# A change to a kernel

A Trainium2 kernel in raw Bass. Each change is traced through the code before it is run; then its result is given, and at the end why.

## The inputs

From the reference program:

~~~python
D_MODEL = 1024
BATCH = 1
SEQ = 256
DEPTH = 2
CHUNK = 64
N_A_LAYERS = DEPTH // 2
N_B_LAYERS = DEPTH - N_A_LAYERS
MIX_WIDTH = D_MODEL
MEM_TOKENS = 256
MEM_HEADS = 4
MEM_WIDTH = D_MODEL // 4
MEM_HEAD_DIM = MEM_WIDTH // MEM_HEADS
A_WIDTH = MIX_WIDTH - MEM_WIDTH
A_HEADS = 4
A_HEAD_DIM = A_WIDTH // A_HEADS
A_CONV = 4
B_HEAD_DIM = 64
B_HEADS = A_WIDTH // B_HEAD_DIM
B_WIDTH = B_HEADS * B_HEAD_DIM
BAND_CHUNKS = 9
BAND = BAND_CHUNKS * CHUNK
KV_PAD = BAND - CHUNK
MAX_REL = 128
REL_SIZE = MAX_REL + CHUNK
D_FF = ((8 * D_MODEL // 3 + 127) // 128) * 128
FFN_CONV = 3
A_IN = 4 * A_WIDTH + 2 * A_HEADS + MEM_WIDTH
B_IN = B_WIDTH + MEM_WIDTH
EPS = 1e-6
GRID_W = 64
CTX_LEN = 256
NA_HEADS = 8
NA_HEAD_DIM = 64
NA_WIDTH = NA_HEADS * NA_HEAD_DIM
NA_KH = 8
NA_KW = 16
HG_HEADS = 4
HG_KEY_DIM = 128
HG_VAL_DIM = 128
HG_KEY = HG_HEADS * HG_KEY_DIM
HG_VAL = HG_HEADS * HG_VAL_DIM
HG_CHUNK = 32
D_FF_2 = 2816
CONV_W = 3
N_EVEN = (DEPTH + 1) // 2
N_ODD = DEPTH // 2
def setup_inputs(seed=0):
    out = dict(first_inputs(seed))
    for name, value in second_inputs(seed + 1).items():
        if name != "x":
            out[name + "_2"] = value
    return out
def setup_inputs(seed=0):
    import zlib
    import numpy as np
    out = dict(_drawn_inputs(seed))
    spreads = {}
    factors = {'a_conv_b': 6.293,
     'ffn_conv_b': 3.687,
     'norm_mix_w_2': 4.556,
     'norm_ffn_w_2': 5.873,
     'na_rpb_2': 8.0,
     'hg_lb_logits_2': 8.0,
     'hg_norm_w_2': 8.0,
     'od_conv_b_2': 64.0,
     'ffn_conv_b_2': 8.0,
     'final_norm_w_2': 8.228}
    for name, (base, spread) in spreads.items():
        noise = np.random.default_rng([zlib.crc32(name.encode()), seed]).standard_normal(out[name].shape)
        drawn = base * np.exp(spread * noise) if base else spread * noise
        out[name] = __import__('jax').numpy.asarray(drawn.astype(out[name].dtype))
    for name, factor in factors.items():
        out[name] = (out[name] * factor).astype(out[name].dtype)
    return out
~~~

## The kernel

This version passes the check below. Parts that the changes do not touch are left out, as marked.

~~~python
import concourse.bass as bass
from concourse import mybir
from contextlib import ExitStack
FP = mybir.dt.float32
FR = mybir.dt.float32r
U32 = mybir.dt.uint32
ACT = mybir.ActivationFunctionType
ALU = mybir.AluOpType
AXX = mybir.AxisListType.X
P = 128
D = 1024
KB = D // P
T = 256
# ... lines 14 to 22 left out
HGH = 4
# ... lines 24 to 29 left out
def beside(order, prefix):
    out = []
    for n, name in enumerate(order):
        if name == "ada":
            out.append((f"{prefix}{order[:n].count(name)}", 1, "ada", None))
            if order[:n].count(name) == 7:
                out.append(("b_out1", 1, "fm", "mix"))
        elif name not in ("b_out0", "b_out1", "-") and name not in order[:n]:
            kind = "tm" if name[:-1] in ("kv_v", "a_v") else "fm"
            out.append((name, 1, kind, "lat2" if name.startswith("b_q") else "lat"))
            if name == "b_q2":
                out.append(("b_out0", 1, "fm", "mix"))
    return out
STREAM = [
    ("mk0", 1, "fm", "ctx"), ("mv0", 1, "tm", "ctx"),
    ("a_qm", 1, "fm", "lat"), *beside(A_BESIDE, None), ("a_qk", 4, "fm", "lat"), ("a_o", 3, "fm", "lat"),
    ("ada_a", 6, "ada", None), ("mk1", 1, "fm", "ctx"), ("ada_a", 2, "ada", None), ("mv1", 1, "tm", "ctx"), ("a_out", 4, "fm", "mix"), ("ffn0", 3 * NI, "ffn", "lat"),
    ("kv_k0", 1, "fm", "lat"), ("b_qm", 1, "fm", "lat2"), *beside(B_BESIDE, "ada_b"),
    ("b_out2", 2, "fm", "mix"), ("ffn1", 3 * NI, "ffn", "lat"),
# ... lines 49 to 58 left out
    ("e_out", 4, "fm", "mix"), ("ffn2", 2, "ffn", "lat"), ("ada_f2", 4, "ada", None), ("ffn2", 3 * NI - 2, "ffn", "lat"),
    ("o_b", 2, "fm", "lat"), ("ada_o", 4, "ada", None), ("o_b", 2, "fm", "lat"),
    ("o_cu", 8, "fm", "lat"), ("o_out", 4, "fm", "mix"),
# ... lines 62 to 65 left out
        self.unit, self.kind, self.half, self.src = unit, kind, half, src
        self.number, self.banked, self.filled = number, banked, filled
def plan():
    jobs, unit, number, banked, last, ada, seen, split = {}, 0, 0, 0, [], {}, 0, [0]
# ... lines 70 to 85 left out
JOBS, NU, LAST, ADA, SPLIT = plan()
# ... lines 87 to 104 left out
def pieces_beside(order, prefix):
    out = {}
    for n, name in enumerate(order):
        if name == "ada":
            out[n] = ("ada", f"{prefix}{order[:n].count(name)}")
        elif name in ("b_out0", "b_out1"):
            j, again = JOBS[name][0], order[:n].count(name)
            out[n] = ("part", (j, OUT_PARTS[again], not again, JOBS["b_out1"][0].unit + 1))
        elif name != "-":
# ... lines 114 to 119 stand in the diff
for _n, _w in [("mix_g", 16), ("ffn_g", 16), ("kv_g", 8), ("fin_g", 8), ("mix_w2", 16), ("ffn_w2", 16),
               ("fin_w2", 8), ("a_conv", 60), ("a_head", 6), ("ffn_conv", 4 * NI * 8), ("od_conv", 32),
               ("ada_b", 96), ("hg_lb", 16), ("hg_w", 4), ("cc", 16), ("gate_b", 8)]:
    VECS[_n] = (_at, _w)
    _at += _w
# ... lines 125 to 132 left out
def build(nc, io, out):
    JN = JOBS
    with ExitStack() as ctx:
        def sb(name, shape, dt=FP):
# ... lines 137 to 147 left out
        mix_hi = sb("mix_hi", [P, KB, T], FR)
        mix_lo = sb("mix_lo", [P, KB, T], FR)
# ... lines 150 to 234 left out
        hg = area(7168, HGH, T)
# ... lines 236 to 262 left out
        def psum(name):
            return ctx.enter_context(nc.psum_tensor(name, [P, 512], FP))
        L = [psum("L0"), psum("L1")]
        Dn = [psum(f"D{i}") for i in range(4)]
        M0 = psum("M0")
        N0 = psum("N0")
        ident = cn("ident")
        m_rows = M0[:, T:512]
        ada_row = sb("ada_row", [P, T])
        m_cols = M0[:, 0:192].rearrange("p (a b) -> p a b", b=2)
        def tile(h, qb, q, k, w, v, mix, bufs, bias=None, needs=None):
            pr = (h % 2) * 64
            return dict(w=w, pr=pr, qb=qb, mix=mix + h // 2, bias=bias, v=v, p=bufs[0], needs=needs,
                        t=bufs[1], q=q[pr:pr + 64, h // 2, qb * P:qb * P + P], k=k(slice(pr, pr + 64), h // 2, w))
# ... lines 277 to 281 left out
        def memory_tiles(layer, q, bufs, needs):
            return [tile(h, qb, q, lambda p, c, w: mkv[p, layer, 0, c * T:c * T + w], T,
                         [mkv[:, layer, 1, kb * 256 + h * 64:kb * 256 + h * 64 + 64] for kb in range(2)],
                         6, bufs, needs=needs) for h, qb in paired(4)]
        T_A = memory_tiles(0, qm, (a_p, a_t), "a_qm")
        T_B = memory_tiles(1, bqm, (b_p, b_t), "b_qm") + \
            [tile(h, qb, bq, lambda p, c, w: bk[p, c, 0:w], P * (qb + 1),
                  [bv[:, kb, h * 64:h * 64 + 64] for kb in range(qb + 1)], 0, (b_p, b_t),
                  band[:, h, P * qb:P * qb + P * (qb + 1)].unsqueeze(1), f"b_q{h // 4}")
             for h, qb in paired(BH)]
        T_N = [tile(h, qb, nq, lambda p, c, w: nk[c][p, 0:w], 512,
                    [nv[:, kb, h * 64:h * 64 + 64] for kb in range(4)], 0, (n_p, n_t),
                    rpb_and_zeros(h * 6 + 2 - 2 * qb))
               for h, qb in paired(8)]
        shared = JOBS["e_nv1"][0].banked % 2
        T_N[0]["needs"], T_N[3 - shared]["needs"], T_N[2 + shared]["needs"] = "e_nq", "e_nv0", "e_nv1"
        FB = {0: [L[0], L[1], Dn[2], Dn[3]], 1: [N0, Dn[1], L[0], L[1]], 2: [L[0], L[1], N0, L[0]]}
# ... lines 299 to 305 stand in the diff
        ld_first = [sem(f"ld_first{i}") for i in range(3)]
        raw_used = [sem(f"raw_used{i}") for i in range(RING)]
        unit_hi = sem("unit_hi")
        job_done, job_evac = sem("job_done"), sem("job_evac")
        out_done = sem("out_done")
        dve_step, act_step = sem("dve_step"), sem("act_step")
        R = {n: sem(n) for n in (
            "ones_set", "sc_clear", "cc_ready", "rows_clear", "ada_out", "ada_turned", "ctx_hi", "ctx_lo", "piece_hi", "piece_lo", "sq_done", "sq_pair", "sq_six", "ss_done", "rv_done", "rs_done", "t_done",
# ... lines 314 to 316 left out
            "ml_post", "ml_rv", "ml_rs", "ml_h", "mix_hi_done", "mix_lo_done", "ffn_half", "ffn_low", "ffn_free", "ffn_y", "ffn_h", "ffn_act", "hdh_done", "hdl_done", "down_done",
# ... lines 318 to 320 left out
        MIX = {"memA": 2, "ml": 4, "memB": 6, "B": 12, "hg": 16, "na": 20, "od": 24}
# ... lines 322 to 363 left out
        def _(gp):
# ... lines 365 to 386 left out
            gp.wait_ge(R["at_o"], len(T_A) + 8)
# ... lines 388 to 393 left out
            gp.wait_ge(R["mix_lo_done"], MIX["hg"])
            gp.dma_start(nbias, io["nax"]).then_inc(ld["nbias"], 16)
            add_squares(6)
            gp.wait_ge(R["mix_lo_done"], MIX["od"])
# ... lines 398 to 400 left out
        def _(act):
            A = nc.scalar
            made, stats, applied, copied = [0], [0], [0], [0]
            def hi(v):
# ... lines 405 to 407 left out
                A.activation(whi[weight_slot(v)][:], raw[v % RING][:], ACT.Copy).then_inc(unit_hi, 1)
            def rows_out():
                name, j = MODS[copied[0]]
                if copied[0] % 4 == 3:
# ... lines 412 to 414 left out
                    A.activation(ada_row[:], m_rows, ACT.Copy).then_inc(R["ada_out"], 1)
# ... lines 416 to 441 left out
            def apply(shift=None, col=0, before=None):
# ... lines 443 to 446 left out
                for k in range(KB):
                    act.wait_ge(R["t_done"], base + k + 1)
                    dst = h_hi[:, k, col:col + T]
                    if shift is None:
                        A.activation(dst, t[:, k, :], ACT.Copy).then_inc(R["h_hi_done"], 1)
# ... lines 452 to 459 left out
            def attention(tl, t0, g0, banks, beside={}, after={}, extra={}):
                pairs = len(tl) // 2
                SB_, PT_, OB = banks
                for s in range(pairs + 3):
                    if s < pairs:
                        for i in (2 * s, 2 * s + 1):
                            a, g = tl[i], t0 + i
# ... lines 467 to 474 left out
                    for i in (2 * s, 2 * s + 1):
# ... lines 476 to 482 left out
                        elif kind == "part":
# ... lines 484 to 489 left out
                            extra[i]()
                        kind, j = beside.get(i - 2, (None, None))
                        if kind == 1 and j in after:
                            act.wait_ge(job_evac, j.banked + 1)
                            after[j]()
# ... lines 495 to 501 stand in the diff
                        w = a["w"]
                        if g >= 2:
                            act.wait_ge(R["at_o"], g)
                        if w <= T:
                            act.wait_ge(R["at_tp"], g + 2)
                            A.activation(a["t"][:, :, 0:w], Dn[2][:].rearrange("p (a b) -> p a b", b=T)[:, :, 0:w], ACT.Copy) \
                                .then_inc(R["at_pt"], 2)
                        else:
                            for c in range(2):
                                act.wait_ge(R["at_tp"], g + c + 1)
                                A.activation(a["t"][c], PT_[c], ACT.Copy).then_inc(R["at_pt"], 1)
# ... lines 513 to 516 left out
            def ffn(name, f, func, token_rows=False):
                j0, u0 = JOBS[name][0].number, JOBS[name][-1].unit - 3 * NI + 1
                w0 = weight_slot(JOBS[name][0].unit)
                def wh(r, b, turn):
# ... lines 521 to 523 left out
                    A.activation(whi[(w0 + r) % SLOTS][:], raw[v % RING][:], ACT.Copy).then_inc(unit_hi, 1)
                def low(i, r, number):
# ... lines 526 to 531 left out
                    A.activation(f_a[:, r % 2, :], ffn_bank(i, r)[:, 0:T], ACT.Copy).then_inc(R["ffn_low"], 1)
# ... lines 533 to 535 left out
                def hidden(i, down, to=hd_hi[:]):
# ... lines 537 to 539 left out
                    A.activation(to, f_h, ACT.Copy).then_inc(R["hdh_done"], 1)
                def x_rows(n):
                    act.wait_ge(R["xt_turned"], n + 1)
                    A.activation(xt[:, n // 2, 512 * (n % 2):512 * (n % 2) + 512], Dn[n][:], ACT.Copy) \
                        .then_inc(R["xt_copied"], 1)
                def gates(n):
                    act.wait_ge(R["gate_turned"], n + 1)
                    A.activation(gate_wide[:, 512 * n:512 * n + 512], M0[:], ACT.Copy).then_inc(R["gate_copied"], 1)
# ... lines 548 to 593 left out
                hidden(i, None, mix_hi[:, 0:2, :])
# ... lines 595 to 598 left out
            for i in range(4):
                b2, c = slice(2 * i, 2 * i + 2), slice(512 * i, 512 * i + 512)
                act.wait_ge(ld_mem[i], 16)
                A.activation(h_hi[:, b2, T:512], t[:, b2, :], ACT.Copy).then_inc(R["ctx_hi"], 1)
# ... lines 603 to 606 left out
                A.activation(whi[0][:, c], raw[0][:, c], ACT.Copy).then_inc(R["piece_hi"] if i < 3 else unit_hi, 1)
# ... lines 608 to 629 left out
            attention(T_A, 0, 0, NARROW, BESIDE_A,
# ... lines 631 to 648 left out
            for h in range(MH + 1):
# ... lines 650 to 657 left out
                if h:
                    _, _, pr = pieces(h - 1)
# ... lines 660 to 663 left out
                    A.activation(m_sq[pr:pr + 64, 1, :], Dn[2][pr:pr + 64, T:512], ACT.Square) \
# ... lines 665 to 741 left out
            for e in range(2 * HGH + 3):
# ... lines 743 to 748 left out
                if 0 < e <= 2 * HGH:
                    act.wait_ge(R["hg_att"], e)
                    A.activation(s_kt.rearrange("p a b -> p (a b)"), Dn[1][:], ACT.Copy).then_inc(R["hg_kdt"], 1)
# ... lines 752 to 785 left out
                if e >= 2 and e % 2 == 0 and e <= 2 * HGH:
                    h = e // 2 - 1
                    act.wait_ge(R["hg_o"], e)
                    A.activation(hf[1][:, h, 0:T], N0[:, 0:T], ACT.Copy).then_inc(R["hg_sq"], 1)
# ... lines 790 to 804 left out
                if e >= 4 and e % 2 == 0:
                    h = e // 2 - 2
                    act.wait_ge(R["hg_h"], h + 1)
                    A.activation(mix_hi[:, 4 + h, :], hf[0][:, h, T:512], ACT.Copy).then_inc(R["mix_hi_done"], 1)
            jobs("e_nq")
            jobs("e_nv0")
            attention(T_N, len(T_A) + len(T_B), 10, WIDE, BESIDE_N)
            jobs("e_out", lambda n, j: square(x, n))
# ... lines 813 to 829 left out
            def o_round(n):
                act.wait_ge(R["od_h"], n + 1)
                A.activation(mix_hi[:, 2 * n:2 * n + 2, :], ocv, ACT.Copy).then_inc(R["mix_hi_done"], 1)
# ... lines 833 to 859 left out
        def _(dve):
# ... lines 861 to 867 left out
            def lo(v):
                dve.wait_ge(unit_hi, SPLIT[v] + 1)
                w = weight_slot(v)
                V.tensor_tensor(wlo[w][:], raw[v % RING][:], whi[w][:].bitcast(FP), ALU.subtract) \
# ... lines 872 to 877 left out
            def bank(j):
                return L[j.banked % 2]
# ... lines 880 to 888 left out
            def stat(dim=D):
                dve.wait_ge(R["ss_done"], stats[0] + 1)
                stats[0] += 1
                step(V.tensor_scalar(var[:], N0[:, 0:T], 1.0 / dim, EPS, ALU.mult, ALU.add))
                sync()
                V.reciprocal(var[:], var[:]).then_inc(R["rv_done"], 1)
            def apply(g, src=None, dst=None, shift=None, col=0, before=None, to_h=True):
# ... lines 896 to 900 left out
                for k in range(KB + 1):
# ... lines 902 to 904 left out
                    if to_h and k:
                        q = k - 1
                        dve.wait_ge(R["h_hi_done"], rounded[0] + q + 1)
                        a, b = h_lo[:, q, col // T, :], h_hi[:, q, col:col + T].bitcast(FP)
# ... lines 909 to 916 left out
            def rows_lo(g, i, col=0):
                for c in (2 * i, 2 * i + 1):
                    dve.wait_ge(R["h_hi_done"], rounded[0] + c + 1)
                    V.scalar_tensor_tensor(h_lo[:, c, col // T, :], x[:, c, :], g(c), h_hi[:, c, col:col + T].bitcast(FP),
# ... lines 921 to 938 left out
            def attention(tl, t0, g0, mixbase, banks, beside={}, evac=None, after={}):
                pairs = len(tl) // 2
                SB_, PT_, OB = banks
                held = []
                for s in range(pairs + 2):
                    fillers = [(i, *beside.get(i, (None, None))) for i in (2 * s, 2 * s + 1)]
                    if s < pairs:
                        for i in (2 * s, 2 * s + 1):
                            a, g = tl[i], t0 + i
# ... lines 948 to 956 left out
                        for i in (2 * s, 2 * s + 1):
                            a, g = tl[i], t0 + i
# ... lines 959 to 966 left out
                    for i, kind, j in fillers:
                        if kind == "part":
# ... lines 969 to 979 left out
                            dve.wait_ge(job_done, j.number + 1)
                            evac[j](bank(j)).then_inc(job_evac, 1)
                        if i in after:
                            after[i]()
                    if 0 <= s - 2 < pairs and s % 2:
# ... lines 985 to 991 stand in the diff
                    upto(JOBS[name][-1].unit)
                    dve.wait_ge(job_evac, JOBS[name][n].banked + 1)
                    rows_lo(g, n)
                def evac(n, j, b):
                    if gate is None:
                        dst = x[:, 2 * n:2 * n + 2, :]
                        return V.tensor_tensor(dst, dst, pair(b[:]), ALU.add)
                    d = [x[:, 2 * n + c, :] for c in range(2)]
                    step(V.scalar_tensor_tensor(d[0], b[:, 0:T], gate(2 * n), d[0], ALU.mult, ALU.add))
                    return V.scalar_tensor_tensor(d[1], b[:, T:512], gate(2 * n + 1), d[1], ALU.mult, ALU.add)
                jobs(name, evac, {} if g is None else {n: (lambda n=n: rows(n - 1)) for n in range(1, 4)})
                if g is not None:
                    rows(3)
            def ffn(name, f, offsets, gate=None, scaled=True, g=None, early=None, rows=None):
# ... lines 1006 to 1008 left out
                def wl(r, b, turn):
                    v, w = u0 + 3 * (2 + b) + r, (d0 + r) % SLOTS
                    dve.wait_ge(unit_hi, turn * (3 * TURN) + (d0 + 3 * (2 + b) + r + 1))
                    V.tensor_tensor(wlo[w][:], raw[v % RING][:], whi[w][:].bitcast(FP), ALU.subtract) \
# ... lines 1013 to 1049 left out
                def hidden(i, h_=hd_hi[:], l_=hd_lo[:]):
                    dve.wait_ge(R["hdh_done"], i + (f * NI + 1))
                    V.tensor_tensor(l_, f_h, h_.bitcast(FP), ALU.subtract).then_inc(R["hdl_done"], 1)
# ... lines 1053 to 1088 left out
                hidden(i, mix_hi[:, 0:2, :], mix_lo[:, 0:2, :])
# ... lines 1090 to 1094 left out
                for n in range(4):
# ... lines 1096 to 1099 left out
                    if gate is None:
                        dst = x[:, 2 * n:2 * n + 2, :]
                        part = f_y if n % 2 else f_g
                        step(V.tensor_tensor(part, pair(Dn[n][:]), over_rows(rs[:]), ALU.mult))
                        sync()
                        V.tensor_tensor(dst, dst, part, ALU.add).then_inc(R["x_ready"], 1)
# ... lines 1106 to 1122 left out
            for i in range(4):
                b2, c = slice(2 * i, 2 * i + 2), slice(512 * i, 512 * i + 512)
                dve.wait_ge(R["ctx_hi"], i + 1)
                V.tensor_tensor(h_lo[:, b2, 1, :], t[:, b2, :], h_hi[:, b2, T:512].bitcast(FP), ALU.subtract) \
# ... lines 1127 to 1131 left out
                V.tensor_tensor(wlo[0][:, c], raw[0][:, c], whi[0][:, c].bitcast(FP), ALU.subtract) \
                    .then_inc(R["piece_lo"] if i < 3 else raw_used[0], 1)
            made[0] = 1
            V.memset(m_rows, 0.0).then_inc(R["rows_clear"], 1)
# ... lines 1136 to 1151 left out
            def gate_copy():
                dve.wait_ge(R["gate_parts"], 1)
                V.tensor_copy(ada_row[:], m_rows).then_inc(R["gate_copy"], 1)
                for h in range(MH):
                    step(V.tensor_copy(m_sel[0:4, h, :], ident[0:4, h:h + 1].to_broadcast([4, P])))
            def gate_rows():
                dve.wait_ge(R["gate_T"], 1)
                bias = vc("gate_b", 0, 2)[0:4].unsqueeze(2).to_broadcast([4, 2, T])
                step(V.tensor_tensor(g_row[0:4, 0:2, :], M0[0:4, :].rearrange("p (a b) -> p a b", b=T), bias, ALU.add))
# ... lines 1161 to 1177 left out
            def gate_columns():
# ... lines 1179 to 1183 left out
                V.memset(m_rows, 0.0).then_inc(R["rows_clear"], 1)
# ... lines 1185 to 1207 left out
            def numerator(h):
                full, half, pr = pieces(h)
# ... lines 1210 to 1248 left out
            for h in range(MH):
                full, half, pr = pieces(h)
# ... lines 1251 to 1253 left out
            for i in range(2):
                b3 = slice(3 * i, 3 * i + 3)
                dve.wait_ge(R["ml_h"], 4 * i + 4)
                dve.wait_ge(R["mix_hi_done"], MIX["memA"] + i + 1)
                V.tensor_tensor(mix_lo[:, b3, :], m_hm[:, b3, :], mix_hi[:, b3, :].bitcast(FP), ALU.subtract) \
                    .then_inc(R["mix_lo_done"], 1)
# ... lines 1260 to 1311 left out
            def ctx_rows(k):
                if k >= 2:
                    c = k - 2
                    dve.wait_ge(R["h_hi_done"], rounded[0] + c + 1)
                    V.scalar_tensor_tensor(h_lo[:, c, 1, :], ctx_t[c % 2], mod[:, 0, c, 1:2],
                                           h_hi[:, c, T:512].bitcast(FP), ALU.add, ALU.subtract).then_inc(R["h_lo_done"], 1)
# ... lines 1318 to 1343 left out
            step(V.scalar_tensor_tensor(var[:], N0[:, T:512], 1.0 / D, v1, ALU.mult, ALU.add))
# ... lines 1345 to 1425 left out
            for n in range(2):
# ... lines 1427 to 1429 left out
                homes[JOBS[f"e_hg{n}"][0]] = hg[:, 2 * n:2 * n + 2, :]
# ... lines 1431 to 1458 left out
            for i in range(1, passes + 4):
# ... lines 1460 to 1472 left out
                if i >= 5 and i % 2 == 1:
                    h = (i - 5) // 2
                    dve.wait_ge(R["mix_hi_done"], MIX["B"] + h + 1)
                    V.tensor_tensor(mix_lo[:, 4 + h, :], hf[0][:, h, T:512], mix_hi[:, 4 + h, :].bitcast(FP),
                                    ALU.subtract).then_inc(R["mix_lo_done"], 1)
# ... lines 1478 to 1486 left out
                if i >= 4 and i % 2 == 0:
# ... lines 1488 to 1490 left out
                    V.scalar_tensor_tensor(hf[0][:, h, T:512], N0[:, T:512], vc("hg_w", h), hg[:, h, :],
# ... lines 1492 to 1513 left out
            def store_nv(n, j, b):
                return V.tensor_copy(nv[:, 2 * (n % 2):2 * (n % 2) + 2, 256 * (n // 2):256 * (n // 2) + 256], pair(b[:]))
            jobs("e_nv0", store_nv, {1: noise_columns})
            step(V.memset(n_zero, 0.0))
            sync()
# ... lines 1519 to 1524 stand in the diff
            ffn("ffn2", 2, CENTRED3, lambda k: mod[:, 0, 40 + k, 0:1])
            stat()
            apply(lambda k: gain[:, 3, k:k + 1], shift=lambda k: mod[:, 1, k, 0:1])
            jobs("o_b", lambda n, j, b: V.tensor_copy(ogb[:, 2 * n:2 * n + 2, :], pair(b[:])),
                 {2: lambda: modulation(1, 24, 40, 4, [(4, 32, 0, "ffn_w2", KB)])})
# ... lines 1530 to 1533 left out
            def short_conv(n):
                dve.wait_ge(job_evac, JOBS["o_cu"][2 * n + 1].banked + 1)
                at = VECS["od_conv"][0] + 8 * n
                if n:
                    dve.wait_ge(R["mix_lo_done"], MIX["na"] + n)
# ... lines 1539 to 1542 left out
            def short_lo(n):
                dve.wait_ge(R["mix_hi_done"], MIX["na"] + n + 1)
                V.tensor_tensor(mix_lo[:, 2 * n:2 * n + 2, :], ocv, mix_hi[:, 2 * n:2 * n + 2, :].bitcast(FP),
                                ALU.subtract).then_inc(R["mix_lo_done"], 1)
# ... lines 1547 to 1556 left out
            residual("o_out", lambda k: mod[:, 1, 16 + k, 0:1])
# ... lines 1558 to 1592 left out
        def _(pe):
            mm = nc.tensor.matmul
            stats, h_in = [0], [0]
            def mm3(dst, w, h, start, stop):
                for n, (a, b) in enumerate(((0, 0), (0, 1), (1, 0))):
                    ins = mm(dst, w[a], h[b], start=start and n == 0, stop=stop and n == 2, skip_group_check=True)
                return ins
            def row_cols(src, k, c, n):
                if src == "mix":
                    return [q[:, k, c:c + n] for q in (mix_hi, mix_lo)]
                return [h_hi[:, k, c:c + n], h_lo[:, k, :, :] if n > T else h_lo[:, k, c // T, c % T:c % T + n]]
            def job(j, first=False, h_base=None, mixed=None, parts=(0, 1), order=range(KB), mid=None, begin=True, end=True,
# ... lines 1605 to 1607 left out
                c0, cw = {"lat": (0, T), "lat2": (T, T), "mix": (0, T), "ctx": (T, T), "both": (0, 512)}[j.src]
# ... lines 1609 to 1613 left out
                b = L[j.banked % 2]
                halves = (0,) if j.kind == "fm2" else parts
                def product(part, k, start, stop):
                    if j.kind in ("fm", "ffn"):
                        dst = b[:, part * T:part * T + T]
                        W = [q[:, k, part * P:part * P + P] for q in w]
# ... lines 1620 to 1624 left out
                    else:
                        dst = b[:, part * 256:part * 256 + 256]
                        at = (c0 if j.kind == "tm" else j.half * T) + part * P
# ... lines 1628 to 1630 left out
                if first:
                    for n, k in enumerate(order):
                        if h_base is not None:
                            pe.wait_ge(R["h_lo_done"], h_base + k + 1)
                        if mixed is not None:
                            pe.wait_ge(R["mix_lo_done"], mixed(k))
                        if ready is not None:
                            ready(k)
                        for part in halves:
                            ins = product(part, k, begin and n == 0 and part == 0, end and n == len(order) - 1)
                        if mid and n == 5:
                            mid()
                else:
                    for part in halves:
                        for k in range(KB):
                            ins = product(part, k, k == 0, k == KB - 1)
                if 1 in parts and end:
                    ins.then_inc(job_done, 1)
            def jobs(name, fresh=False, after={}, mixed=None, order=range(KB), mid=None, begun={}):
                for n, j in enumerate(JOBS[name]):
                    rest = [k for k in order if k not in begun.get(n, ())]
                    job(j, n in begun or n == 0 and (fresh or mixed is not None), h_in[0] if fresh else None, mixed,
                        order=rest, mid=mid, begin=n not in begun)
# ... lines 1654 to 1657 left out
            def turn(n):
                pe.wait_ge(R["ada_out"], n + 1)
                for c in range(2):
                    ins = mm(m_cols[:, 8 * n + c:8 * n + 8:2, :], ada_row[:, c * P:c * P + P], cn("fold"), start=True, stop=True)
                ins.then_inc(R["ada_turned"], 1)
            def modulate(n, first=False):
# ... lines 1664 to 1667 left out
                for i in range(2):
                    for g in range(4):
                        k = 2 * g + i
                        ins = mm(m_rows[32 * g:32 * g + 8, :], sc[:, k, 6 - 2 * u:14 - 2 * u],
                                 raw[v % RING][:, k * 256:k * 256 + 256], start=i == 0 and u == 0, stop=i == 1 and u == 3)
                ins.then_inc(raw_used[v % RING], 1)
            def sums(i):
                pe.wait_ge(R["sq_done"], 4 * stats[0] + i + 1)
                for k in (2 * i, 2 * i + 1):
                    ins = mm(N0[:, 0:T], ones[:, 0:P], sq[:, k, :], start=k == 0, stop=k == KB - 1)
# ... lines 1678 to 1683 left out
            def last_sums():
                pe.wait_ge(R["sq_six"], SIX.index(stats[0]) + 1)
                mm(N0[:, 0:T], ones[:, 0:P], sq[:, 0, :], start=True, stop=False)
                pe.wait_ge(R["sq_done"], 4 * stats[0] + 4)
                for k in (6, 7):
                    ins = mm(N0[:, 0:T], ones[:, 0:P], sq[:, k, :], start=False, stop=k == 7)
                ins.then_inc(R["ss_done"], 1)
                stats[0] += 1
            def residual(name, mixed, order=range(KB), late=False, begun={}):
                if name == "e_out":
                    pe.wait_ge(R["mix_lo_done"], MIX["na"])
                jobs(name, mixed=mixed, order=order, begun=begun)
                if not late:
                    last_sums()
            def attention(tl, t0, g0, mixbase, banks, beside={}, after={}, mixed=None, lead=False):
                pairs = len(tl) // 2
                SB_, PT_, OB = banks
                if lead:
                    job(beside[0][1], parts=(0,))
                for s in range(pairs + 2):
                    if s < pairs:
                        for i in (2 * s, 2 * s + 1):
                            a, g = tl[i], t0 + i
# ... lines 1707 to 1710 left out
                            mm(SB_[g % len(SB_)][:, 0:a["w"]], a["q"], a["k"], start=True, stop=True) \
                                .then_inc(R["at_sc"], 1)
                    for i in (2 * s, 2 * s + 1)[lead and s == 0:]:
# ... lines 1714 to 1716 left out
                        elif kind == "part":
                            job(j[0], True, None, mixed, order=j[1], begin=j[2], end=False)
                        elif kind is not None:
                            job(j, parts=(kind,))
                        if i in after:
                            after[i]()
                    if 0 <= s - 2 < pairs:
# ... lines 1724 to 1736 stand in the diff
                    if 0 <= s - 1 < pairs:
                        for c, a in enumerate(tl[2 * s - 2:2 * s]):
                            g = t0 + 2 * s - 2 + c
                            pe.wait_ge(R["at_nrm"], g + 1)
                            if g >= 2:
                                pe.wait_ge(R["at_pt"], g - c)
                            for kb in range(a["w"] // P):
                                ins = nc.tensor.transpose(PT_[c][:, kb * P:kb * P + P],
                                                          a["p"][g % 4][:, kb * P:kb * P + P], ident)
                            ins.then_inc(R["at_tp"], 1)
            def boundary_sums(i):
                pe.wait_ge(R["sq_done"], 4 * stats[0] + i + 1)
                for k in (2 * i, 2 * i + 1):
                    mm(N0[:, 0:T], ones[:, 0:P], sq[:, k, :], start=k == 0, stop=k == KB - 1, skip_group_check=True)
                pe.wait_ge(R["sg_done"], 2 * i + 2)
                for k in (2 * i, 2 * i + 1):
                    ins = mm(N0[:, T:512], ones[:, 0:P], sg[:, k, :], start=False, stop=k == KB - 1, skip_group_check=True)
# ... lines 1754 to 1762 left out
            def gate_turns(n):
# ... lines 1764 to 1766 left out
                for k in range(4):
                    ins = mm(M0[:, k * P:k * P + P], mod[:, 1, 40 + 4 * n + k, 0:1].to_broadcast([P, P]), ident,
                             start=True, stop=True)
                ins.then_inc(R["gate_turned"], 1)
            def ffn(name, f, mid=None, behind=sums, token_rows=False, then=None):
# ... lines 1772 to 1774 left out
                def wide(w, bank, part, k):
                    mm(bank[:], w[0][:, k, part * P:part * P + P], h_all[:, k, 0:512],
                       start=k == 0, stop=False, skip_group_check=True)
                def rest(w, bank, part):
                    for k in range(KB):
                        ins = mm(bank[:, T:512], w[1][:, k, part * P:part * P + P], h_hi[:, k, 0:T],
                                 start=False, stop=k == KB - 1, skip_group_check=True)
                    ins.then_inc(job_done if part else R["ffn_half"], 1)
                def weights(slot):
                    return [q[slot][:].rearrange("p (k n) -> p k n", n=256) for q in (whi, wlo)]
                def first_chunk():
# ... lines 1786 to 1788 left out
                    for k in range(KB):
                        pe.wait_ge(R["h_lo_done"], h_in[0] + k + 1)
                        for part in range(2):
                            wide(w, ffn_bank(0, part), part, k)
                        if mid and k == 5:
                            mid()
                    for part in range(2):
                        rest(w, ffn_bank(0, part), part)
                    h_in[0] += KB
                def chunk(unit_used, slot, i, which):
                    pe.wait_ge(*unit_used)
                    w = weights(slot)
                    for part in range(2):
                        r = 2 * which + part
                        if isinstance(i, int) and i == 1 and part == 0 and which == 0:
                            pe.wait_ge(R["rv_done"], stats[0])
                        elif isinstance(i, int) and i == 1 and which:
                            pe.wait_ge(R["ffn_free"], 4 * NI * f + 1 + part)
                        elif not isinstance(i, int) or i > 1:
                            pe.wait_ge(R["ffn_free"], i * 4 + (4 * NI * f + (0, 0, -1, 1)[r]))
                        for k in range(KB):
                            wide(w, ffn_bank(i, r), part, k)
                        rest(w, ffn_bank(i, r), part)
# ... lines 1812 to 1814 left out
                def down(unit_used, slot, i, first=False):
                    pe.wait_ge(*unit_used)
                    pe.wait_ge(R["hdl_done"], i + f * NI)
                    w = [q[slot][:].rearrange("p (k n) -> p k n", n=D) for q in (whi, wlo)]
# ... lines 1819 to 1833 left out
                def last_down():
# ... lines 1835 to 1839 left out
                    if token_rows:
                        for n in range(4):
                            at, c = (n // 2) * P, 512 * (n % 2)
                            for kt in range(2):
                                ins = mm3(Dn[n][:], [q[:, kt, at:at + P] for q in (mix_hi, mix_lo)],
# ... lines 1845 to 1847 left out
                    for c in range(KB):
                        for kt in range(2):
                            ins = mm3(Dn[c // 2][:, (c % 2) * T:(c % 2) * T + T],
                                      [q[:, kt, c * P:c * P + P] for q in w],
                                      [q[:, kt, :] for q in (mix_hi, mix_lo)], False, kt == 1)
# ... lines 1853 to 1895 left out
            def gate_products():
                pe.wait_ge(ld["gate"], 16)
                pe.wait_ge(R["rows_clear"], 1)
                for i in range(2):
                    for g in range(4):
                        ins = mm(m_rows[32 * g:32 * g + 8, :], gw[:, 2 * g + i, :], t[:, 2 * g + i, :],
                                 start=i == 0, stop=i == 1)
                ins.then_inc(R["gate_parts"], 1)
            def gate_fold():
                pe.wait_ge(R["gate_copy"], 1)
                for which in range(2):
                    ins = mm(M0[0:4, which * T:which * T + T], cn("fold")[:, 4 * which:4 * which + 4], ada_row[:],
# ... lines 1908 to 1911 left out
            attention(T_A, 0, 0, 0, NARROW, BESIDE_A, {4: gate_fold}, lead=True)
            jobs("a_qk")
            pe.wait_ge(R["row_ready"], 1)
            for tb in range(2):
                ins = nc.tensor.transpose(M0[:, 4 * tb:4 * tb + 4], g_row[0:4, 0, tb * P:tb * P + P],
# ... lines 1917 to 1919 left out
            def scores(h):
                full, half, pr = pieces(h)
                hp = slice(pr, pr + 64)
                sel = m_sel[0:4, h, :]
                mm(Dn[1][:, 0:T], sel, g_row[0:4, 4, :], start=True, stop=True)
                mm(Dn[1][:, T:512], sel, g_row[0:4, 5, :], start=True, stop=True)
                for sb_, (c, w) in enumerate(((0, T), (T, P))):
                    q0 = T - w
                    mm(Dn[0][:, c:c + w], ak[:, full, sb_ * P:sb_ * P + P], aq[:, full, q0:T],
                       start=True, stop=False)
                    ins = mm(Dn[0][:, c:c + w], ak[hp, half, sb_ * P:sb_ * P + P], aq[hp, half, q0:T],
                             start=False, stop=True)
                ins.then_inc(R["ml_s"], 1)
            def weighted(dst, lhs):
                mm(dst, lhs(0), m_p[:, 0:T], start=True, stop=False)
                return mm(dst[:, P:T], lhs(1), m_p[:, T:T + P], start=False, stop=True)
# ... lines 1936 to 1938 left out
            pe.wait_ge(R["rows_clear"], 2)
            pe.wait_ge(R["mix_lo_done"], MIX["memA"])
            scores(0)
            job(JOBS["a_o"][1])
            for h in range(MH):
                full, half, pr = pieces(h)
                hp = slice(pr, pr + 64)
# ... lines 1946 to 1951 left out
                weighted(Dn[2][hp, T:512], lambda s: av[:, s, half * P + pr:half * P + pr + 64])
# ... lines 1953 to 1956 left out
                mm(N0[:, 0:T], ones[:, 0:P], m_sq[:, 0, :], start=True, stop=False)
                mm(N0[:, 0:T], ones[hp, 0:P], m_sq[hp, 1, :], start=False, stop=True).then_inc(R["ml_ss"], 1)
# ... lines 1959 to 1965 left out
            residual("a_out", lambda k: MIX["memA"] + (k // 3 + 1 if k < 6 else 0), [6, 7, 0, 1, 2, 3, 4, 5], late=True)
# ... lines 1967 to 1970 left out
            for tb in range(2):
                ins = mm(Dn[2][:, tb:tb + 1], rs[0:1, tb * P:tb * P + P], ones[0:1, 0:1], start=True, stop=True)
            ins.then_inc(R["rs_turn"], 1)
            def b_mixed(k):
                return MIX["memB"] + k + 1 if k < 6 else MIX["ml"] + k - 5
            attention(T_B, len(T_A), 2, MIX["ml"], NARROW, BESIDE_B, mixed=b_mixed, lead=True)
            turn(3)
            h_in[0] += KB
            residual("b_out", b_mixed, [6, 7, 0, 1, 2, 3, 4, 5], late=True, begun=B_BEGUN)
            ffn("ffn1", 1, last_sums, behind=boundary_sums)
            def split_entry(ja, jb):
                s = weight_slot(ja.unit)
                w = [r[s][:].rearrange("p (k n) -> p k n", n=256) for r in (whi, wlo)]
                ba, bb = L[ja.banked % 2], L[jb.banked % 2]
# ... lines 1985 to 2008 left out
            def head_turn(h, first):
                pe.wait_ge(R["hg_sc"], 2 * h + 2)
                for tb in range(2):
                    ins = mm(N0[:, T + tb * P:T + tb * P + P], hf[1][:, h, tb * P:tb * P + P], ident,
                             start=first and tb == 0, stop=True, skip_group_check=True)
                ins.then_inc(R["hg_tr"], 1)
            for e in range(2 * HGH):
                h, d = e // 2, e % 2
                pe.wait_ge(R["hg_kd"], e + 1)
                for tb in range(2):
                    mm(Dn[0][:, tb * P:tb * P + P], s_k[d][:, tb * P:tb * P + P], s_q[d][:, tb * P:tb * P + P],
# ... lines 2020 to 2034 left out
                for tb in range(2):
                    mm(Dn[1][:, 0:P], s_kt[:, 2 + tb, :], hv[:, 2 + tb, h * P:h * P + P], start=tb == 0,
                       stop=tb == 1)
                for tb in range(2):
                    ins = mm(Dn[2 + tb][:], s_kt[:, tb, :], s_vb[:, tb, :], start=True, stop=True)
# ... lines 2040 to 2049 left out
                for tb in range(2):
                    mm(N0[:, tb * P:tb * P + P], s_am[d][:, tb * P:tb * P + P], hv[:, tb, h * P:h * P + P],
                       start=d == 0 and tb == 0, stop=False, skip_group_check=True)
                for tb in range(2):
                    for c in range(4):
                        at = (4 * tb + c) * CH
                        ins = mm(N0[c * CH:c * CH + CH, tb * P:tb * P + P], s_q[d][:, at:at + CH], s_st[:, 4 * tb + c, :],
                                 start=False, stop=d == 1, skip_group_check=True)
                ins.then_inc(R["hg_o"], 1)
                if e and H_ADA[e][2] is not None:
                    modulate(H_ADA[e][2])
            job(JOBS["e_nq"][0])
            head_turn(HGH - 1, True)
            job(JOBS["e_nq"][1])
# ... lines 2064 to 2071 stand in the diff
            for n in range(3):
                modulate(ADA["ada_o"] + n)
            jobs("o_b", fresh=True, after={0: lambda: modulate(ADA["ada_o"] + 3), 1: lambda: turn(8)})
            jobs("o_cu")
            residual("o_out", lambda k: MIX["na"] + k // 2 + 1)
# ... lines 2077 to 2081 left out
def kernel(**inputs):
# ... lines 2083 to 2111 left out
    for n in range(3):
        by_name.update({f"kv_k{n}": kv[n], f"kv_v{n}": kv[3 + n], f"b_q{n}": bw[n]})
    bo = units(a["b_w_out"][0])
    by_name.update(b_q2=np.stack([bw[2], bo[0]]), ada7=np.stack([late[7], bo[1]]))
# ... lines 2116 to 2188 left out
    for n in arrays:
        arrays[n] = np.ascontiguousarray(arrays[n])
        io[n] = nc.dram_tensor(f"in_{n}", arrays[n].shape, FP, kind="ExternalInput").ap()
    out = nc.dram_tensor("out_0", (2, P, D), FP, kind="ExternalOutput").ap()
# ... lines 2193 to 2196 left out
~~~

## The check

Each version is built for the chip and then run in the instruction-level simulator with its race detector on. The run must end, and the outputs must be finite and agree with the reference within bounds. A version can fail by a data race, a semaphore race, a deadlock, NaN or inf, wrong values, a read of memory that it has not written, or a refusal by the build. The simulator fills memory that was never written with NaN and refuses most reads of bytes that still belong to an earlier tile.

## Change 1, to the kernel above

~~~diff
--- before.py
+++ after.py
@@ -114,6 +114,9 @@
             out[n] = (order[:n].count(name), JOBS[name][0])
     return out
 BESIDE_N = {n: (n, JOBS["e_nv1"][0]) for n in range(2)}
+BESIDE_N.update({slot: ("part", (JOBS["e_out"][n], blocks, blocks[0] == 4, JOBS["e_out"][1].unit)) for slot, n, blocks in
+                 ((4, 0, (4, 5)), (8, 0, (6, 7)), (12, 1, (4, 5)), (16, 1, (6,)), (18, 1, (7,)))})
+E_BEGUN = {n: (4, 5, 6, 7) for n in range(2)}
 BESIDE_A, BESIDE_B = pieces_beside(A_BESIDE, None), pieces_beside(B_BESIDE, "ada_b")
 VECS = {}
 _at = 0
@@ -299,7 +302,7 @@
         def ffn_bank(i, r):
             return FB[i if isinstance(i, int) and i < 2 else 2][r]
         NARROW = ([Dn[0], Dn[1]], [Dn[2][:, 0:T], Dn[2][:, T:512]], [N0[:, 0:T], Dn[3][:, 0:T]])
-        WIDE = ([Dn[0], Dn[1], L[0], L[1]], [Dn[2][:], Dn[3][:]], [N0[:, 0:T], m_rows])
+        WIDE = ([Dn[0], Dn[1], M0], [Dn[2][:], Dn[3][:]], [N0[:, 0:T]])
         ld = {n: sem(f"ld_{n}") for n in ("x", "vec", "con", "gate", "ctx", "band", "nbias", "hcons", "finw", "crow")}
         raw_full = [sem(f"raw_full{i}") for i in range(RING)]
         ld_mem = [sem(f"ld_mem{i}") for i in range(4)]
@@ -495,7 +498,7 @@
                     if 0 <= s - 2 < pairs and s % 2:
                         gg = (s - 2) // 2
                         act.wait_ge(R["at_o"], t0 + 4 * gg + 4)
-                        A.activation(mix_hi[:, tl[4 * gg]["mix"], :], OB[(g0 + gg) % 2], ACT.Copy) \
+                        A.activation(mix_hi[:, tl[4 * gg]["mix"], :], OB[(g0 + gg) % len(OB)], ACT.Copy) \
                             .then_inc(R["mix_hi_done"], 1)
                     if 0 <= s - 1 < pairs:
                         a, g = tl[2 * s - 2], t0 + 2 * s - 2
@@ -985,7 +988,7 @@
                         gg = (s - 2) // 2
                         m = tl[4 * gg]["mix"]
                         dve.wait_ge(R["mix_hi_done"], mixbase + gg + 1)
-                        V.tensor_tensor(mix_lo[:, m, :], OB[(g0 + gg) % 2], mix_hi[:, m, :].bitcast(FP),
+                        V.tensor_tensor(mix_lo[:, m, :], OB[(g0 + gg) % len(OB)], mix_hi[:, m, :].bitcast(FP),
                                         ALU.subtract).then_inc(R["mix_lo_done"], 1)
             def residual(name, gate=None, g=None):
                 def rows(n):
@@ -1519,6 +1522,7 @@
             dve.wait_ge(ld["nbias"], 16)
             attention(T_N, len(T_A) + len(T_B), 10, MIX["hg"], WIDE, BESIDE_N,
                       {JOBS["e_nv1"][0]: lambda b: store_nv(3, None, b)})
+            V.memset(m_rows, 0.0).then_inc(R["rows_clear"], 1)
             residual("e_out", lambda k: mod[:, 0, 16 + k, 0:1])
             stat()
             apply(lambda k: gain[:, 2, k:k + 1], shift=lambda k: mod[:, 0, 24 + k, 0:1])
@@ -1724,13 +1728,13 @@
                         two, g = tl[2 * s - 4:2 * s - 2], t0 + 2 * s - 4
                         gg = (s - 2) // 2
                         pe.wait_ge(R["at_pt"], g + 2)
-                        if s % 2 == 0 and gg >= 2:
-                            pe.wait_ge(R["mix_lo_done"], mixbase + gg - 1)
+                        if s % 2 == 0 and gg >= len(OB):
+                            pe.wait_ge(R["mix_lo_done"], mixbase + gg - len(OB) + 1)
                         last = len(two[0]["v"]) - 1
                         for kb in range(last + 1):
                             for c, a in enumerate(two):
                                 q0 = a["qb"] * P
-                                ins = mm(OB[(g0 + gg) % 2][a["pr"]:a["pr"] + 64, q0:q0 + P], a["v"][kb],
+                                ins = mm(OB[(g0 + gg) % len(OB)][a["pr"]:a["pr"] + 64, q0:q0 + P], a["v"][kb],
                                          a["t"][c][:, kb * P:kb * P + P] if a["w"] > T else a["t"][:, c, kb * P:kb * P + P],
                                          start=kb == 0, stop=kb == last)
                         ins.then_inc(R["at_o"], 2)
@@ -2064,8 +2068,11 @@
             jobs("e_nv0", after={1: lambda: turn(6)})
             pe.wait_ge(R["mix_lo_done"], MIX["hg"])
             pe.wait_ge(R["mod_ready"], 3)
-            attention(T_N, len(T_A) + len(T_B), 10, MIX["hg"], WIDE, BESIDE_N)
-            residual("e_out", lambda k: MIX["hg"] + (k + 1 if k < 4 else 0), [4, 5, 6, 7, 0, 1, 2, 3])
+            def e_mixed(k):
+                return MIX["hg"] + (k + 1 if k < 4 else 0)
+            attention(T_N, len(T_A) + len(T_B), 10, MIX["hg"], WIDE, BESIDE_N, mixed=e_mixed)
+            residual("e_out", e_mixed, [4, 5, 6, 7, 0, 1, 2, 3], begun=E_BEGUN)
+            pe.wait_ge(R["rows_clear"], 3)
             for n in range(4):
                 modulate(ADA["ada_f2"] + n, n == 0)
             ffn("ffn2", 2)
~~~

### Trace

1. Hunks in order.
- `BESIDE_N` gains parts at slots 4, 8, 12, 16, 18 for `e_out` jobs 0 and 1, blocks 4 to 7; `E_BEGUN` names them.
- `WIDE`: score banks go from Dn0, Dn1, L0, L1 to Dn0, Dn1, M0; output banks go from N0 and M0's upper half to N0[:, 0:T] alone.
- ACT and DVE index `OB` modulo its length.
- DVE gains a memset of `m_rows` with `rows_clear`.
- PE's reuse wait on `OB` becomes general.
- PE passes `mixed` and `begun`, then waits for `rows_clear` 3.

2. Tile counts. T_A has 4 heads × 2 = 8 tiles; T_B has 8 + 12 × 2 = 32; so t0 = 40. T_N has 16 tiles, pairs = 8. PE and DVE run s = 0..9, so slots 0..19; ACT runs s = 0..10. Slots 16 and 18 fall at s = 8 and 9, inside the filler loop, which lies outside `if s < pairs`. All five parts are issued on PE.

3. Score banks. g = 40 takes 40 % 3 = 1 (Dn1), 41 takes M0, 42 takes Dn0, 43 Dn1, and the last, 55, takes Dn1. PE writes `SB_[g % len(SB_)]`. Lines 1707-1710, holding the reuse wait, and the readers in 948-966 are left out. NARROW with 2 banks and old WIDE with 4 go through the same function, so its length is already variable. Could three banks starve? At s, tiles 2s and 2s+1 need 2s-3 and 2s-2 consumed. Both were scored by s-1, and their softmax precedes any work depending on step s. No cycle is visible.

4. What is in M0 when g = 41 is written? `m_cols` is M0[:, 0:192]; old attention left those columns intact, while scores of width 512 overwrite them. Does a turn made before the attention get read after it? PE waits `mod_ready` 3 after turn(6). The next printed modulation, `modulation(1, 24, 40, 4, ...)`, covers 16 columns. One turn writes `m_cols[:, 8 * n + c:8 * n + 8:2, :]` for c = 0, 1, eight columns, so it needs two turns. The later ones are the turn fed by `ada_f2` and turn(8) fed by `ada_o`, both after this attention. Also `shift=mod[:, 1, k, 0:1]` is used before that modulation, so its source was taken earlier. The modulation body is left out, so this is consistency, not proof.

5. Does a pending M0 access meet the scores on the bank? turn(6) waits for `ada_out` 7, so ACT's copy of `m_rows` is done. DVE's column read is covered by `mod_ready` 3. M0 has no other visible user during the attention. Adjacent scores use different row halves (pr 0 and 64) but also different banks, since g and g+1 differ modulo 3. The row-tile collision in the Trainium skill's PSUM page needs one bank.

6. Output bank by hand. gg = 0 is filled at s = 2 and 3; ACT waits `at_o` 44 at s = 3, copies, and gives `mix_hi_done` 17. DVE waits 17, subtracts, gives `mix_lo_done` 17. PE at s = 4 has gg = 1 ≥ 1 and waits 16 + 1 - 1 + 1 = 17. Middle: gg = 2 at s = 6 waits 18. Last: gg = 3 at s = 8 waits 19. Each overwrite of N0 follows both reads.
For NARROW the length is 2, so the expression is mixbase + gg - 1, as before.

7. Is that wait a cycle? At s = 3 PE issues scores 6 and 7, then the products that raise `at_o` to 44, then transposes. ACT's exponentials at s = 3 precede its copy and, of PE's work at s = 3, need only scores 6 and 7. DVE's normalisation at s = 3 needs those exponentials, then its subtraction needs ACT's copy. Nothing there needs PE's s = 4 work, so 17 arrives. N0's first write is behind the wait for `MIX["hg"]` = 16, after the head results were read out.

8. Partial sums in the L banks. `e_nv1` takes L[shared] at slots 0 and 1. If banked numbers follow the stream, `e_out` 0 takes the other bank and `e_out` 1 takes L[shared] again at slot 12. Scores no longer use L, so sums begun at slots 4 and 12 survive. `T_N[3 - shared]` and `T_N[2 + shared]` still carry the needs on `e_nv0` and `e_nv1`; these tiles are at s = 1, and the first product reading `nv` is at s = 2, so value readiness is kept.

9. Flags. Job 0: slot 4 blocks (4, 5) begins because `blocks[0] == 4`; slot 8 (6, 7) does not. Job 1: slot 12 begins, 16 and 18 continue with 6 and 7. `start` occurs only for part 0 of the first block; it clears the whole bank's bits, and part 1 then overwrites on clear bits. The rest in `jobs` is [0, 1, 2, 3] with `begin=n not in begun` False, so it accumulates; each block is added once. `end=False` keeps `job_done` from counting early, and the final call increments once. Jobs 2 and 3 are whole.

10. Inputs of the parts. `e_mixed(4..7)` = 16, already met; blocks 4 to 7 are the hg heads, while T_N writes mix 0..3 only. Blocks 0..3 need 17..20, and `residual` waits for `MIX["na"]` = 20. No stale mix block is read.

11. Weights for the parts. The ACT and DVE branches for "part" are left out. The fourth element is `JOBS["e_out"][1].unit` here and `JOBS["b_out1"][0].unit + 1` in B. Does the missing + 1 leave job 1 unconverted? If the bound is inclusive, B prepares one unit beyond b_out1 and E stops at `e_out` 1, which suffices. `upto(JOBS[name][-1].unit)` in `residual` names a last unit, in an inclusive style. An exclusive bound would hang PE at slot 12. The body is not printed, so this remains the weakest point.

12. The added memset. DVE reaches it after its subtraction for gg = 3, which needed `at_o` 56, hence every softmax and every ACT score read. PE touches M0 next in `modulate`, after waiting `rows_clear` 3. Printed increments are 1, 2 and this one; waits for 1 and 2 come earlier. DVE does not depend on `modulate` before the memset. Zero fp32 to PSUM from VectorE is legal. It clears M0's upper half, so unused rows of `m_rows` hold zeros for `fold`, and the first matmul's `start` handles the bits.

13. Remaining operands. M0 is a [P, 512] fp32 tensor like Dn0, so `M0` as a score bank with width 512 stays in one bank. `kind == 1 and j in after` does not evaluate a part tuple. No SBUF is added.

14. Weighing. Output reuse, accumulation flags and the clear all close on printed lines. The riskiest new access is the score write over `m_cols`, covered by `pe.wait_ge(R["mod_ready"], 3)`; the unit bound of step 11 is the residual doubt, and would show as a hang. The forecast is a pass.

Verdict before the run: it passes the check (chance of passing: 77 in 100).

### Result

The version passed the check. It also gave the right result on a Trainium2 chip.

## Why change 1 passed

A near version failed with a data race:

~~~text
PsumBankConflict: PSUM bank conflict (core 0): PE WRITE(N0) and the earlier DVE READ(N0) both use PSUM bank 7, partitions 0-31, and nothing orders them: the earlier instruction is DVE instruction #1160 and engine PE is only synchronized with DVE instructions through #1155.
Prior Instruction I-5170 : DVE TensorTensor wait:S[mix_hi_done]>=17 out=[dt.float32r@mix_lo_set:[[2048, 128], [1, 256]]] in=[dt.float32@N0_set:[[512, 128], [1, 256]], dt.float32@mix_hi_set:[[2048, 128], [1, 256]]] op=AluOpType.subtract  update:S[mix_lo_done]++1
[cut]
~~~

From that version to this one (the hunks that bear on the fault; 2 others are left out):

~~~diff
--- before.py
+++ after.py
@@ -303,5 +303,5 @@
             return FB[i if isinstance(i, int) and i < 2 else 2][r]
         NARROW = ([Dn[0], Dn[1]], [Dn[2][:, 0:T], Dn[2][:, T:512]], [N0[:, 0:T], Dn[3][:, 0:T]])
-        WIDE = ([Dn[0], Dn[1], M0], [Dn[2][:], Dn[3][:]], [N0[:, 0:T], N0[:, T:512]])
+        WIDE = ([Dn[0], Dn[1], M0], [Dn[2][:], Dn[3][:]], [N0[:, 0:T]])
         ld = {n: sem(f"ld_{n}") for n in ("x", "vec", "con", "gate", "ctx", "band", "nbias", "hcons", "finw", "crow")}
         raw_full = [sem(f"raw_full{i}") for i in range(RING)]
@@ -1729,11 +1729,11 @@
                         gg = (s - 2) // 2
                         pe.wait_ge(R["at_pt"], g + 2)
-                        if s % 2 == 0 and gg >= 2:
-                            pe.wait_ge(R["mix_lo_done"], mixbase + gg - 1)
+                        if s % 2 == 0 and gg >= len(OB):
+                            pe.wait_ge(R["mix_lo_done"], mixbase + gg - len(OB) + 1)
                         last = len(two[0]["v"]) - 1
                         for kb in range(last + 1):
                             for c, a in enumerate(two):
                                 q0 = a["qb"] * P
-                                ins = mm(OB[(g0 + gg) % 2][a["pr"]:a["pr"] + 64, q0:q0 + P], a["v"][kb],
+                                ins = mm(OB[(g0 + gg) % len(OB)][a["pr"]:a["pr"] + 64, q0:q0 + P], a["v"][kb],
                                          a["t"][c][:, kb * P:kb * P + P] if a["w"] > T else a["t"][:, c, kb * P:kb * P + P],
                                          start=kb == 0, stop=kb == last)
~~~

The easiest place to break is the attention output bank, because DVE still reads one group while PE is ready to write the next. With `[N0[:, 0:T]]`, group 1 at s = 4 meets `gg >= len(OB)` and waits for `mixbase + gg - len(OB) + 1` = 17. That is the value DVE's subtraction for group 0 produces. The subtraction itself waits for ACT's copy, so both reads precede the write.

The near version listed `N0[:, 0:T], N0[:, T:512]`. Group 0 has index 10 % 2 = 0 and group 1 has 11 % 2 = 1: different columns, same bank. Its `gg >= 2` let group 1 start with no wait on `mix_lo_done`. The message shows DVE #1160, `wait:S[mix_hi_done]>=17`, reading 256 columns of N0, with PE synchronized only through #1155. The PE instruction is not printed; it is likely group 1's first product.

The rule comes from the message and from the skill's PSUM page: two engines must be ordered by bank and quadrant, and disjoint columns do not help. The kernel before the change used `N0[:, 0:T], m_rows`, two banks, so a distance of two groups was enough. The near version on a chip: not run.

The trace in hindsight. The forecast was right. Step 6 decided it: its waits 17, 18 and 19 recount correctly, and the first of them, 17, is what the near version lacked for group 1. Steps 3, 4, 5, 8 and 11 leaned on left-out lines or a guess: the score-bank reuse wait, the reach of `modulation`, the tile order inside `paired`, the `banked` numbers, and the "part" branches. For this build and input, the pass and the correct chip result settle the step 11 doubt about the missing `+ 1`: no hang occurred. They also show that overwriting `m_cols` did not spoil the results.

To carry over. When the output buffers of a pipelined loop are moved or reduced in number, count them by PSUM bank, not by slice, and recompute the first group that must wait and the value it waits for.
